# A change to a kernel

A Trainium2 kernel in raw Bass. Each change is traced through the code before it is run; then its result is given, and at the end why.

## The inputs

From the reference program:

~~~python
D_MODEL = 1024
BATCH = 1
SEQ = 128
DEPTH = 1
DEC_BATCH = 1
DEC_SEQ = 2048
PAST_LEN = 128
GRID_W = 64
D_HYENA = 512
D_RET = 512
N_RET_HEADS = 4
RET_HEAD_DIM = D_RET // N_RET_HEADS
RET_CHUNK = 128
SHORT_CONV = 3
FILTER_EMB = 33
FILTER_HIDDEN = 64
N_EXPERTS = 16
EC_CAPACITY_FACTOR = 2
D_EXPERT = 1024
ROPE_BASE = 10000.0
EPS = 1e-6
IN_COLS = 3 * D_HYENA + 4 * D_RET + 2 * D_MODEL
kernel_name = "hybrid_hyena_retention_ec_dit_step"
F32 = jnp.float32
~~~

The reference program's inputs, by name, type and shape:

~~~text
x_prompt: float32 [1, 128, 1024]
x_sample: float32 [1, 2048, 1024]
state_ret_fwd: float32 [1, 1, 4, 128, 128]
state_ret_bwd: float32 [1, 1, 4, 128, 128]
c: float32 [1, 1024]
c_ctx: float32 [1024]
w_mod: float32 [1, 1024, 6144]
b_mod: float32 [1, 6144]
norm1_g: float32 [1, 1024]
w_in: float32 [1, 1024, 5632]
hy_conv_w: float32 [1, 3, 1536]
hy_conv_b: float32 [1, 1536]
hy_f_w1: float32 [1, 33, 64]
hy_f_b1: float32 [1, 64]
hy_f_freq: float32 [1, 64]
hy_f_w2: float32 [1, 64, 64]
hy_f_b2: float32 [1, 64]
hy_f_w3: float32 [1, 64, 1024]
hy_decay: float32 [1, 1024]
hy_bias: float32 [1, 512]
ret_decay_fwd: float32 [1, 4]
ret_decay_bwd: float32 [1, 4]
ret_gn_g: float32 [1, 512]
w_hy_o: float32 [1, 512, 1024]
w_ret_o: float32 [1, 512, 1024]
w_out: float32 [1, 1024, 1024]
norm2_g: float32 [1, 1024]
w_router: float32 [1, 1024, 16]
w_e_gate: float32 [1, 16, 1024, 1024]
w_e_up: float32 [1, 16, 1024, 1024]
w_e_down: float32 [1, 16, 1024, 1024]
norm_f_g: float32 [1024]
~~~

## The kernel

This version passes the check below. Parts that the changes do not touch are left out, as marked.

~~~python
import numpy as np
import concourse.bass as bass
from concourse import mybir
from contextlib import ExitStack
F32 = mybir.dt.float32
I32 = mybir.dt.int32
BF16 = mybir.dt.bfloat16
F32R = mybir.dt.float32r
ALU = mybir.AluOpType
ACT = mybir.ActivationFunctionType
AX = mybir.AxisListType
P = 128
DM = 1024
KT = DM // P
LAT, CTX = 2048, 128
NLAT = LAT // P
# ... lines 17 to 21 left out
NE, CAP, CCAP = 16, 2 * LAT // 16, 2 * CTX // 16
# ... lines 23 to 26 left out
GRID_W = 64
class Steps:
    def __init__(self, sem, steps):
        self.sem = sem
# ... lines 31 to 34 left out
    def at(self, rnd, step):
        return (rnd + 2) * self.k + self.steps.index(step) + 1
    def inc(self, step):
        assert self.steps[self.next % self.k] == step, (self.steps[self.next % self.k], step)
        self.next += 1
        return self.sem, 1
# ... lines 41 to 54 left out
def makers(nc, ctx, s, phase):
    sb = lambda n, sh, dt=F32: ctx.enter_context(nc.sbuf_tensor(f"{phase}_{n}", sh, dt))
    pb = lambda n, sh: ctx.enter_context(nc.psum_tensor(f"{phase}_{n}", sh, F32))
    def sem(n):
        s["own"].append(s["stack"].enter_context(nc.semaphore(f"{phase}_{n}")))
        return s["own"][-1]
# ... lines 61 to 64 left out
        for sem in each if isinstance(each, list) else [each]:
            sp.sem_inc(sem, HAD)
def retire(sp, s):
    for sem in s["last"]:
# ... lines 69 to 71 left out
def constants():
    f8 = np.float64
    c = {}
    c["ident"] = np.eye(P)
    def position_features(pos, L):
        t = pos / (L - 1)
        ang = (2 * np.pi * pos / L)[:, None] * np.linspace(1e-4, 15, 16)[None, :]
        return np.concatenate([t[:, None], np.cos(ang), -np.sin(ang)], axis=1).T, t
    n2, j = np.meshgrid(np.arange(N2), np.arange(K1), indexing="ij")
    ahead, behind = (32 * j + n2).ravel().astype(f8), (LAT - 32 * j - n2).ravel().astype(f8)
    zf, tf = position_features(ahead, LAT)
    zb, tb = position_features(behind, LAT)
    cf, ctf = position_features(np.arange(CTX, dtype=f8), CTX)
    cb, ctb = position_features(CTX - np.arange(CTX, dtype=f8), CTX)
# ... lines 86 to 91 left out
    n1, k1 = np.arange(P)[:, None], np.arange(K1)[None, :]
    ph = -2 * np.pi * n1 * (k1 + 0.5) / P
    f1 = np.stack([np.cos(ph), np.sin(ph)], axis=2).reshape(P, P)
    f1[64:] *= -1.0
    c["f1"] = f1
    up = np.zeros((P, 2, P))
    up[:64, 0], up[64:, 1] = f1[:64], f1[:64]
    c["f1u"] = up.reshape(P, 2 * P)
    n2, k2 = np.arange(N2), np.arange(N2)
    tg = np.zeros((PAIRS, P, 384))
    for p in range(PAIRS):
        for b in range(2):
            kk = 2 * p + b
            ph = -2 * np.pi * (n2[:, None] * (kk + 0.5) / 4096 + n2[:, None] * k2[None, :] / N2)
# ... lines 106 to 115 left out
    n1, k1 = np.arange(K1)[None, :], np.arange(K1)[:, None]
    ph = 2 * np.pi * n1 * (k1 + 0.5) / P
    c["f2"] = (np.stack([np.cos(ph), -np.sin(ph)], axis=1) * (2.0 / 4096)).reshape(P, K1)
    n, k = np.arange(256)[:, None], np.arange(P)[None, :]
    ph = -2 * np.pi * n * (k + 0.5) / 256
    cc = np.concatenate([np.cos(ph), np.sin(ph)], 1)
    cc[128:] *= -1.0
    c["cf"] = np.concatenate([cc[:128], cc[128:]], 1)
    ph = 2 * np.pi * np.arange(P)[None, :] * (np.arange(P)[:, None] + 0.5) / 256
    c["ci"] = np.concatenate([np.cos(ph), -np.sin(ph)], 1) * (2.0 / 256)
    inv = 10000.0 ** (-np.arange(32) / 32.0)
    pos = np.arange(LAT)
    ar, ac = (pos // GRID_W)[:, None] * inv, (pos % GRID_W)[:, None] * inv
    cos = np.concatenate([np.cos(ar), np.cos(ar), np.cos(ac), np.cos(ac)], 1)
    sin = np.concatenate([-np.sin(ar), np.sin(ar), -np.sin(ac), np.sin(ac)], 1)
    cos = np.concatenate([cos, np.ones((CTX, P))])
    sin = np.concatenate([sin, np.zeros((CTX, P))])
    c["rope"] = np.concatenate([cos, sin, cos * HD ** -0.5, sin * HD ** -0.5], 1).reshape(NT, P, 512)
    j, i = np.arange(P)[:, None], np.arange(P)[None, :]
    c["dist"] = np.concatenate([np.maximum(i - j, 0), np.maximum(j - i, 0),
                                np.broadcast_to(i + 1, (P, P)), np.broadcast_to(P - i, (P, P))], 1)
    c["expo"] = np.concatenate([P - 1 - j, j], 1)
    q = np.arange(P)
# ... lines 139 to 144 stand in the diff
TWO_PI_A, TWO_PI_B = 6.28125, 1.93500518798828125e-3
TWO_PI_C = 2 * np.pi - TWO_PI_A - TWO_PI_B
ROUND = 1.5 * 2.0 ** 23
def phase_filters(nc, d, s):
    CH, WB = 12, 3
    CHUNKS = [(512 * b, min(512, TOK - 512 * b)) for b in range(5)]
    with ExitStack() as ctx:
        sb, pb, sem, counted = makers(nc, ctx, s, "filters")
        wm = sb("wm", [P, WB, KT, 512])
        cond = sb("cond", [P, KT, 2])
# ... lines 155 to 158 left out
        parts = sb("parts", [P, 2, 512])
# ... lines 160 to 169 left out
        f1 = sb("f1", [P, P])
# ... lines 171 to 189 left out
        PM, VM = counted("pe_mod", ["parts"]), counted("dve_mod", ["parts"])
# ... lines 191 to 199 left out
        with nc.Block() as block:
            @block.sync
            def _(sp):
# ... lines 203 to 206 left out
                for h, (r1, r2) in enumerate(((0, 0), (33, 64))):
# ... lines 208 to 213 left out
                for dst, src in ((w3, "f_w3"), (negt, "negt"), (f1, "f1"), (cf, "cf"), (bias0, "hy_bias")):
                    sp.dma_start(dst[:], d[src]).then_inc(ld, 16)
# ... lines 216 to 221 left out
                sp.dma_start(s["ident"][:], d["ident"]).then_inc(lc, 16)
                def chunk(t):
                    if t >= WB:
                        sp.wait_ge(PM.sem, PM.at(t - WB, "parts"))
# ... lines 226 to 244 left out
            def _(pe):
                for steps in (PL, PM, PR, PT, PS):
                    steps.give(pe)
                def layer(n, w, src):
# ... lines 249 to 252 left out
                    pe.matmul(pa[:, b, 0:m], w[:], src[:, at:at + m], start=True, stop=True).then_inc(*PL.inc("z"))
                def mod_parts(t):
                    pe.wait_ge(wld[t % WB], 16 * (t // WB + 1))
                    pe.wait_ge(VM.sem, VM.at(t - 2, "parts"))
# ... lines 257 to 260 left out
                    mm.then_inc(*PM.inc("parts"))
                def mod_row(t):
                    pe.wait_ge(VM.sem, VM.at(t, "parts"))
                    pe.wait_ge(VR.sem, VR.at(t - 1, "row"))
                    pe.matmul(pmt[0:2, :], sel[:], parts[:, t % 2, :], start=True, stop=True).then_inc(*PR.inc("row"))
# ... lines 266 to 314 left out
            def _(act):
# ... lines 316 to 329 left out
                def sine(n):
# ... lines 331 to 336 left out
                    for h in range(2):
                        rows = slice(64 * h, 64 * h + 64)
                        if b < 4:
                            to = hid2[rows, 8 * b:8 * b + 8, 64 * h:64 * h + 64]
# ... lines 341 to 371 left out
            def _(v):
# ... lines 373 to 379 left out
                v.tensor_tensor(fb[:], fcol[:, 0:3:2], fcol[:, 1:2].broadcast_to([P, 2]), ALU.mult).then_inc(bar, 1)
                def reduced(n):
# ... lines 382 to 384 left out
                    v.tensor_scalar(r, a, float(1 / (2 * np.pi)), ROUND, ALU.mult, ALU.add).then_inc(*VL.inc("r"))
                    v.wait_ge(VL.sem, VL.at(n, "r"))
                    v.tensor_scalar(r, r, -ROUND, None, ALU.add).then_inc(*VL.inc("q"))
                    v.wait_ge(VL.sem, VL.at(n, "q"))
                    v.scalar_tensor_tensor(a, r, -TWO_PI_A, a, ALU.mult, ALU.add).then_inc(*VL.inc("a"))
                    v.wait_ge(VL.sem, VL.at(n, "a"))
                    v.scalar_tensor_tensor(a, r, -TWO_PI_B, a, ALU.mult, ALU.add).then_inc(*VL.inc("b"))
                    v.wait_ge(VL.sem, VL.at(n, "b"))
                    v.scalar_tensor_tensor(r, r, -TWO_PI_C, a, ALU.mult, ALU.add).then_inc(*VL.inc("c"))
                    v.wait_ge(VL.sem, VL.at(n, "c"))
                    v.tensor_scalar(a, r, 3.1415925, -3.1415925, ALU.min, ALU.max).then_inc(*VL.inc("m"))
                def mod_parts(t):
                    v.wait_ge(PM.sem, PM.at(t, "parts"))
                    v.wait_ge(PR.sem, PR.at(t - 2, "row"))
                    v.tensor_copy(parts[:, t % 2, :], pm[:, t % 2, :]).then_inc(*VM.inc("parts"))
                def mod_row(t):
                    v.wait_ge(PR.sem, PR.at(t, "row"))
                    cut = slice(512 * t, 512 * t + 512)
                    v.tensor_tensor(mrow[:, cut], pmt[0:2, :], bmod[:, cut], ALU.add).then_inc(*VR.inc("row"))
                def taps_of(t):
# ... lines 405 to 414 left out
                    v.tensor_tensor(taps[0:1, t % 2, :], taps[0:1, t % 2, :], bias0[:], ALU.add).then_inc(*VT.inc("taps"))
# ... lines 416 to 482 left out
    sb = lambda n, sh, dt=F32: ctx.enter_context(nc.sbuf_tensor(n, sh, dt))
    return {
        "own": [], "last": [], "stack": ExitStack(), "last_stack": ExitStack(),
        "ident": sb("ident", [P, P]),
        "scale1": sb("scale1", [P, KT, 2]),
        "shift1": sb("shift1", [P, KT, 2]),
        "aff": sb("aff", [P, NT, NE]),
    }
def log_decays_vector(v, lg, raw, tmp, done_a, done_v):
# ... lines 492 to 494 left out
    v.tensor_scalar(w, y, 1.0, None, ALU.add).then_inc(done_v, 1)
    v.wait_ge(done_a, 2)
    v.tensor_scalar(a, w, -1.0, 1e-30, ALU.add, ALU.max).then_inc(done_v, 1)
# ... lines 498 to 503 left out
    v.tensor_tensor(e, e, a, ALU.add).then_inc(done_v, 1)
# ... lines 505 to 514 left out
def phase_tokens(nc, d, s):
    with ExitStack() as ctx:
        sb, pb, sem, counted = makers(nc, ctx, s, "tokens")
# ... lines 518 to 548 left out
        ldw, ldc = [sem(f"ld_w{n}") for n in range(3)], sem("ld_c")
# ... lines 550 to 571 left out
        with nc.Block() as block:
            @block.sync
            def _(sp):
                had(sp, hst, qst, vst, kst, sst)
                sp.dma_start(raw[:], d["ret_decay"].partition_broadcast(P)).then_inc(ldc, 16)
                sp.dma_start(expo[:], d["expo"]).then_inc(ldc, 16)
                sp.dma_start(gn[:], d["ret_gn_g"].partition_broadcast(P)).then_inc(ldc, 16)
                sp.dma_start(state[:, 0, :], d["state_f"]).then_inc(ldc, 16)
# ... lines 580 to 622 left out
                sp.wait_ge(ldc, 64)
# ... lines 624 to 628 left out
                for h in range(2):
# ... lines 630 to 633 left out
                    sp.wait_ge(sst[h], 16 * (NLAT // 2) + HAD)
# ... lines 635 to 691 left out
            def _(act):
# ... lines 693 to 699 left out
                act.activation(dec[:], lg[:], ACT.Exp, scale=float(P)).then_inc(cs, 1)
# ... lines 701 to 752 left out
            def _(v):
# ... lines 754 to 756 left out
                v.wait_ge(ldc, 64)
                log_decays_vector(v, lg, raw, tmp, ca, cv)
                v.wait_ge(cs, 4)
                def front(t, h, cond, k):
# ... lines 761 to 763 left out
                    for m in range(KT // 2, KT):
                        v.tensor_scalar(hT[:, m, :], tp[:, P * m:P * m + P], s["scale1"][:, m, cond:cond + 1],
                                        s["shift1"][:, m, cond:cond + 1], ALU.mult, ALU.add).then_inc(*VF.inc(f"h{m}"))
# ... lines 767 to 775 left out
                def turn(t, h, k, n, name):
# ... lines 777 to 792 left out
                    v.tensor_tensor(qk[:, n, :], cosm[:], sinm[:], ALU.add).then_inc(*VB.inc(name))
# ... lines 794 to 796 left out
                def back_2(t, h, k):
# ... lines 798 to 801 left out
                    for e in range(HEADS):
# ... lines 803 to 805 left out
                        else:
                            v.wait_ge(VB.sem, VB.at(t - 1, f"s{e}"))
                            v.scalar_tensor_tensor(state[:, 1 - h, cut], state[:, h, cut], dec[:, e:e + 1],
                                                   pq[2][:, cut], ALU.mult, ALU.add).then_inc(*VB.inc(f"s{e}"))
# ... lines 810 to 829 left out
            def _(g):
                GB.give(g)
                g.wait_ge(cs, 4)
                g.wait_ge(ldc, 64)
# ... lines 834 to 851 left out
def phase_hyena_in(nc, d, s):
    GR = N2 // 4
    with ExitStack() as ctx:
        sb, pb, sem, counted = makers(nc, ctx, s, "hyin")
# ... lines 856 to 864 left out
        f1 = sb("f1u", [P, 2 * P])
# ... lines 866 to 883 left out
        ldc = sem("ld_hyc")
# ... lines 885 to 893 left out
        with nc.Block() as block:
            @block.sync
            def _(sp):
                had(sp, xst, cst, ust)
                sp.dma_start(conv[:], d["conv"].rearrange("i p z k -> p i z k")).then_inc(ldc, 16)
                sp.dma_start(f1[:], d["f1u"]).then_inc(ldc, 16)
# ... lines 900 to 926 left out
            def _(pe):
                PS.give(pe)
                pe.wait_ge(ldc, 32)
                def block_of(i, h, k):
# ... lines 931 to 967 left out
                    pe.transpose(pt[:, 0, 0:P], u[:, LAT:TOK], s["ident"][:]).then_inc(*PS.inc("TC"))
# ... lines 969 to 973 left out
            def _(act):
                AS.give(act)
                AW.give(act)
                act.wait_ge(ldc, 32)
# ... lines 978 to 1009 left out
                for m in range(len(PIECES)):
                    act.wait_ge(hld[m % 4], 16 * (m // 4 + 1))
                    src, at = piece(m)
                    act.activation(at(hh), src, ACT.Copy).then_inc(h_act, 1)
# ... lines 1014 to 1018 left out
            def _(v):
                VS.give(v)
                VW.give(v)
                v.wait_ge(ldc, 32)
# ... lines 1023 to 1028 left out
                def block_of(i):
                    def convolve(m):
                        v.wait_ge(AS.sem, AS.at(i, f"c{m}"))
                        for step, (tap, off) in (("a", (0, 0)), ("b", (2, 2))):
                            if step == "b":
                                v.wait_ge(VS.sem, VS.at(i, f"a{m}"))
                            v.scalar_tensor_tensor(c[:, m % 2, 1:ZW - 1], z[:, off:off + ZW - 2],
                                                   conv[:, take(i, 1), m, tap], c[:, m % 2, 1:ZW - 1],
                                                   ALU.mult, ALU.add).then_inc(*VS.inc(f"{step}{m}"))
# ... lines 1038 to 1060 left out
                for m in range(len(PIECES)):
                    v.wait_ge(h_act, m + 1)
                    src, at = piece(m)
                    v.tensor_tensor(at(hl), src, at(hh).bitcast(F32), ALU.subtract).then_inc(h_dve, 1)
# ... lines 1065 to 1070 left out
def phase_spectrum(nc, d, s):
    SL = 4
    LOOP = PAIRS - SL
    with ExitStack() as ctx:
        sb, pb, sem, counted = makers(nc, ctx, s, "spectrum")
# ... lines 1076 to 1102 left out
        with nc.Block() as block:
# ... lines 1104 to 1126 left out
            def _(pe):
# ... lines 1128 to 1142 left out
                def back(t, m):
                    pe.wait_ge(VS.sem, VS.at(t, "a1"))
# ... lines 1145 to 1188 left out
def phase_hyena_out(nc, d, s):
    with ExitStack() as ctx:
        sb, pb, sem, counted = makers(nc, ctx, s, "hyout")
# ... lines 1192 to 1200 left out
        pr = sb("pr", [P, 4, 512])
        yc = sb("yc", [P, CB, P])
        py = pb("py", [P, 4, 512])
        pc = pb("pc", [P, 3, 512])
        ldc, stc = sem("ld_c4"), sem("st_c4")
# ... lines 1206 to 1210 left out
        with nc.Block() as block:
            @block.sync
            def _(sp):
                had(sp, st)
                for dst, src in ((uc[:], d["uctx"]), (kc[:], d["cspec"].rearrange("a p c -> p a c")), (cf[:], d["cf"]),
                                 (ci[:], d["ci"]), (f2[:], d["f2"]),
                                 (xc[:], d["x2"][:, :, LAT + 2:LAT + 2 + CTX].rearrange("i p c -> p i c"))):
                    sp.dma_start(dst, src).then_inc(ldc, 16)
# ... lines 1219 to 1237 left out
            def _(pe):
                PS.give(pe)
                pe.wait_ge(ldc, 96)
# ... lines 1241 to 1259 left out
            def _(v):
                VS.give(v)
                v.wait_ge(cpe, 1)
                v.wait_ge(ldc, 96)
                for n, (r, k) in enumerate(((0, 0), (1, 1), (0, 1), (1, 0))):
                    v.tensor_tensor(pr[:, n, :], pc[:, r, :], kc[:, k, :], ALU.mult).then_inc(cdv, 1)
                v.wait_ge(cdv, 4)
                v.tensor_tensor(pr[:, 0, :], pr[:, 0, :], pr[:, 1, :], ALU.subtract).then_inc(cdv, 1)
                v.wait_ge(cdv, 5)
                v.tensor_tensor(pr[:, 1, :], pr[:, 2, :], pr[:, 3, :], ALU.add).then_inc(cdv, 1)
# ... lines 1270 to 1282 left out
def phase_retention(nc, d, s):
    SL = 4
    LOOP = 12
    with ExitStack() as ctx:
        sb, pb, sem, counted = makers(nc, ctx, s, "retention")
# ... lines 1288 to 1313 left out
        ldc = sem("ld_c5")
# ... lines 1315 to 1336 left out
        with nc.Block() as block:
            @block.sync
            def _(sp):
                had(sp, st)
                sp.dma_start(raw[:], d["ret_decay"].partition_broadcast(P)).then_inc(ldc, 16)
                sp.dma_start(dist[:].rearrange("p a b -> p (a b)"), d["dist"]).then_inc(ldc, 16)
                sp.dma_start(back_state[:, 0, :], d["state_b"]).then_inc(ldc, 16)
                def load(r, m, k):
                    t = chunk(r)
                    context = isinstance(r, int) and r == NLAT
                    if not (isinstance(r, int) and r < SL):
                        sp.wait_ge(PO.sem, PO.at(r - SL, "o"))
                        sp.wait_ge(VB.sem, VB.at(r - SL, "y"))
                        sp.wait_ge(GB.sem, GB.at(r - SL, "sum"))
# ... lines 1351 to 1366 left out
            def _(pe):
# ... lines 1368 to 1370 left out
                pe.wait_ge(ldc, 48)
# ... lines 1372 to 1379 left out
                def outputs(r, m):
# ... lines 1381 to 1385 left out
                    if not context:
                        pe.wait_ge(GB.sem, GB.at(r - 1, "sum"))
# ... lines 1388 to 1418 left out
            def _(act):
# ... lines 1420 to 1423 left out
                act.wait_ge(ldc, 48)
                act.activation(dec[:], lg[:], ACT.Exp, scale=float(P)).then_inc(cs, 1)
# ... lines 1426 to 1454 left out
            def _(v):
                VF.give(v)
                VB.give(v)
                v.wait_ge(ldc, 48)
# ... lines 1459 to 1463 left out
                for e in range(HEADS):
                    v.scalar_tensor_tensor(mask[:, e, :], dist[:, 1, :], lg[:, 4 + e:5 + e], mask[:, e, :],
                                           ALU.mult, ALU.add).then_inc(cv, 1)
                v.wait_ge(ca, 3)
                v.tensor_tensor(mask[:], mask[:], s["ident"][:].unsqueeze(1).broadcast_to([P, HEADS, P]), ALU.add)\
# ... lines 1469 to 1505 left out
            def _(g):
# ... lines 1507 to 1509 left out
                g.wait_ge(ldc, 48)
# ... lines 1511 to 1518 left out
                def state(r, m, k):
                    h = m % 2
                    g.wait_ge(GB.sem, GB.at(r - 1, "sum"))
# ... lines 1522 to 1527 left out
                    g.tensor_tensor(back_state[:, 1 - h, :], back_state[:, 1 - h, :], kvb[:, m, :], ALU.add)\
                     .then_inc(*GB.inc("sum"))
# ... lines 1530 to 1537 left out
def phase_merge(nc, d, s):
    HC = KT // 2
    ROUNDS = 2 * len(SPANS)
    with ExitStack() as ctx:
        sb, pb, sem, counted = makers(nc, ctx, s, "merge")
# ... lines 1543 to 1555 left out
        py = pb("py6", [P, 2, 2, 512])
# ... lines 1557 to 1576 left out
        with nc.Block() as block:
            @block.sync
            def _(sp):
# ... lines 1580 to 1596 left out
                def projections(c):
                    if c >= HC:
                        sp.wait_ge(PS.sem, PS.at(4, f"yr{c - HC}"))
                    for j, src in enumerate(("w_hy_o", "w_ret_o")):
                        sp.dma_start(wy[:, c % HC, j], d[src][:, :, P * c:P * c + P]).then_inc(wld[c % HC], 16)
# ... lines 1602 to 1610 left out
                for r in range(ROUNDS):
                    half, b = r // 5, r % 5
# ... lines 1613 to 1615 left out
                    for c in range(HC):
# ... lines 1617 to 1621 left out
                        sp.dma_start(d["merged"][:, HC * half + c, at:at + n], m[:, c % 2, 0:n]).then_inc(st[c % 2], 16)
# ... lines 1623 to 1630 left out
            def _(pe):
                PS.give(pe)
                def body(r, half, h, k, n):
                    for c in range(HC):
                        p = c % 2
                        pe.wait_ge(w_dve, HC * half + c + 1)
# ... lines 1637 to 1645 left out
                        pe.wait_ge(wld[c], 32 * (half + 1))
                        if c == 0:
                            pe.wait_ge(yld[h], k * 32 + (64 * half + 32) if h < 2 else 32)
# ... lines 1649 to 1726 left out
def phase_out(nc, d, s):
    LOOP = NLAT - 2
    with ExitStack() as ctx:
        sb, pb, sem, counted = makers(nc, ctx, s, "out")
# ... lines 1731 to 1739 left out
        ml = sb("mT_low", [P, 2, KT, P], F32R)
# ... lines 1741 to 1753 left out
        pr = pb("pr", [P, NE])
# ... lines 1755 to 1769 left out
        with nc.Block() as block:
            @block.sync
            def _(sp):
# ... lines 1773 to 1780 left out
                def stores(t, h, k, more):
                    at, ahead = (t * P, (t + 2) * P) if isinstance(t, int) else (sp.snap(t * P), sp.snap((t + 2) * P))
# ... lines 1783 to 1864 left out
            def _(act):
# ... lines 1866 to 1886 left out
                def router(t, h):
                    act.wait_ge(VR.sem, VR.at(t, "mx"))
                    act.activation(ex[:, h, :], pr[:], ACT.Exp, bias=mx[:, h:h + 1], accum_out=sm[:, h:h + 1])\
                       .then_inc(*AR.inc("ex"))
                front(0, 0, 0)
                for j, (c, k) in enumerate(PIECES):
# ... lines 1893 to 1896 left out
                with act.Fori(0, LOOP // 2, 1) as i:
# ... lines 1898 to 1905 left out
            def _(v):
                VB.give(v)
                v.memset(eps[:], EPS).then_inc(cv, 1)
                def front(t, h):
                    v.wait_ge(AF.sem, AF.at(t, "high"))
                    v.tensor_tensor(ml[:, h].rearrange("p a b -> p (a b)"), mT[:, h].rearrange("p a b -> p (a b)"), mh[:, h].rearrange("p a b -> p (a b)").bitcast(F32),
# ... lines 1912 to 1915 left out
                for j, (c, k) in enumerate(PIECES):
# ... lines 1917 to 1921 left out
                v.scalar_tensor_tensor(scale[:], scale[:], 1.0, gn[:].unsqueeze(1).broadcast_to([P, 2, DM]),
                                       ALU.add, ALU.mult).then_inc(cv, 1)
                v.wait_ge(cv, 2)
                def back(t, h, k, n, more):
# ... lines 1926 to 1929 left out
                    v.tensor_tensor(x[:, h, :], x[:, h, :], t1[:], ALU.add).then_inc(*VB.inc("x"))
# ... lines 1931 to 1937 left out
                    v.tensor_tensor(row[:, h, 0:DM], row[:, h, 0:DM], shift[:, n, :], ALU.add).then_inc(*VB.inc("h2"))
# ... lines 1939 to 1943 left out
                def router(t, h):
                    v.wait_ge(PR.sem, PR.at(t, "r"))
                    v.tensor_reduce(mx[:, h:h + 1], pr[:], AX.X, ALU.max, negate=True).then_inc(*VR.inc("mx"))
# ... lines 1947 to 1949 left out
                    v.tensor_scalar(s["aff"][:, take(t, 1), :].squeeze(1) if isinstance(t, int) else
                                    s["aff"][:, take(t, 1), :], ex[:, h, :], sm[:, h:h + 1], None, ALU.mult)\
                     .then_inc(*VR.inc("aff"))
# ... lines 1953 to 1955 left out
                with v.Fori(0, LOOP // 2, 1) as i:
# ... lines 1957 to 1959 left out
                for t in range(LOOP + 1, NT + 1):
                    if t < NT:
                        back(t, t % 2, t // 2, int(t == NLAT), t + 2 < NT)
                    router(t - 1, (t - 1) % 2)
SLOTS = CAP + CCAP
GROUPS = [(0, P), (P, P), (CAP, CCAP)]
STREAM = ["g0", "u0"] + sum([[f"g{f}", f"u{f}", f"d{f - 1}"] for f in range(1, KT)], []) + [f"d{KT - 1}"]
NS = len(STREAM)
LEAD = 2
RINGS = {"gu": 4, "d": 4}
STAGES = {"gu": 4, "d": KT}
CUT = DM // 4
def place(name):
    return ("d", int(name[1])) if name[0] == "d" else ("gu", 2 * int(name[1]) + (name[0] == "u"))
def named(kind, n):
# ... lines 1975 to 1981 stand in the diff
        wh = {kind: sb(f"w_high_{kind}", [P, RINGS[kind], DM], F32R) for kind in RINGS}
        wl = {kind: sb(f"w_low_{kind}", [P, RINGS[kind], DM], F32R) for kind in RINGS}
# ... lines 1984 to 1993 stand in the diff
        below = sb("below", [P, NLAT, CAP], BF16)
        below_c = sb("below_c", [P, CCAP], BF16)
        ones = sb("ones", [P, 1], BF16)
        ids = sb("ids", [P, 2, 3], I32)
        sids = sb("sids", [P, 2, 3], I32)
        vals = sb("vals", [P, 2, 3])
        xs = sb("xg", [P, 3, ROW])
        xh = sb("xT_high", [P, 2, KT, SLOTS], F32R)
        xl = sb("xT_low", [P, 2, KT, SLOTS], F32R)
        act_g = sb("act_g", [P, SLOTS])
        full = sb("full", [P, 2, CAP])
        full_c = sb("full_context", [P, KT, CCAP])
        hh = sb("hid_high", [P, 2, CAP], F32R)
        hl = sb("hid_low", [P, 2, CAP], F32R)
        warm = sb("silu_first", [P, 1])
# ... lines 2009 to 2028 stand in the diff
        Q1 = counted("pe_route", ["prob", "above", "ahead", "slots", "pos"])
        PW = counted("pe_stream", STREAM + ["context"])
        PI = counted("pe_ids", ["ids"])
        PX = counted("pe_xT", [f"x{k}" for k in range(KT)])
        PD = counted("pe_dn", [f"d{n}" for n in range(4)])
        AW, VW = counted("act_high", STREAM), counted("dve_low", STREAM)
        AG = counted("act_g", [f"g{f}" for f in range(KT)])
        AX, VX = (counted(f"{n}_xT", [f"x{k}" for k in range(KT)]) for n in ("act", "dve"))
        VG = counted("dve_hid", [f"{n}{f}" for f in range(KT) for n in "mcl"])
        AH = counted("act_hid", [f"h{f}" for f in range(KT)])
        AC = counted("act_ctx", [f"c{j}" for j in range(4)])
        VM = counted("dve_below", [f"m{n}" for n in range(NLAT)] + ["mc"])
# ... lines 2041 to 2043 left out
        LOOP = NE - 2
        def experts(eng, body):
            with eng.Fori(0, LOOP // 2, 1) as i:
                for h in range(2):
                    body(i * 2 + h, h, i, True, True)
            for e in range(LOOP, NE):
                body(e, e % 2, e // 2, e + 1 < NE, e + 2 < NE)
        def ahead(e, at):
            return (e, at) if at < NS else (e + 1, at - NS)
        def back(e, kind, n):
            return (e, named(kind, n)) if n >= 0 else (e - 1, named(kind, n + COUNT[kind]))
# ... lines 2055 to 2060 stand in the diff
                    sp.dma_start(gate2[:, n, :], d["mod"][n:n + 1, 5 * DM:6 * DM].partition_broadcast(P)).then_inc(ldc, 16)
                def loads(e):
                    for at, name in enumerate(STREAM):
                        kind, n = place(name)
                        j = n % STAGES[kind]
                        r, freed = back(e, kind, n - STAGES[kind])
                        sp.wait_ge(VW.sem, VW.at(r, freed))
                        if kind == "d":
                            sp.wait_ge(PW.sem, PW.at(r, "context"))
                        sp.dma_start(raw[kind][:, j:j + 1, :], d["w_stream"][take(e * NS + at, 1)].rearrange("e p c -> p e c"))\
                          .then_inc(rld[kind][j], 16)
                with sp.Fori(0, NE, 1) as e:
                    loads(e)
                sp.wait_ge(PW.sem, PW.at(NE - 1, "context"))
                retire(sp, s)
            @block.tensor
            def _(pe):
                for steps in (PW, PI, PX, PD):
# ... lines 2079 to 2095 stand in the diff
                    mm = pe.transpose(pr[:, 1, P * n:P * n + P], scan[:, n, :], s["ident"][:])
                mm.then_inc(*Q1.inc("pos"))
                pe.wait_ge(R1.sem, R1.at(0, "ones"))
                def index(e):
                    pe.wait_ge(VM.sem, VM.at(e, "mc"))
                    pe.wait_ge(VI.sem, VI.at(e - 1, "i2"))
                    for half in range(2):
                        for n in range(NLAT):
                            pe.matmul(pi[:, half:half + 1], below[:, n, P * half:P * half + P], ones[:],
                                      start=(n == 0), stop=(n == NLAT - 1))
                    pe.matmul(pi[0:CCAP, 2:3], below_c[:], ones[:], start=True, stop=True).then_inc(*PI.inc("ids"))
                def turn(q, to):
                    for n, (at, m) in enumerate(GROUPS):
                        mm = pe.transpose(to[:, at:at + m], xs[0:m, n, P * q:P * q + P], s["ident"][0:m, 0:m])
# ... lines 2110 to 2115 left out
                def column(e, h, f, name, to):
# ... lines 2117 to 2119 left out
                    for q in range(KT):
                        cut = slice(P * q, P * q + P)
                        mm = product(pe, to[:, 0:SLOTS], (high[:, w, cut], low[:, w, cut]), (xh[:, h, q, :], xl[:, h, q, :]),
# ... lines 2123 to 2140 left out
                def down_context(e):
                    pe.wait_ge(AC.sem, AC.at(e - 1, "c3"))
                    for f in range(KT):
                        for c in range(4):
                            mm = pe.matmul(pcx[32 * c:32 * c + CCAP, 0:CUT], full_c[:, f, :], raw["d"][:, f, CUT * c:CUT * c + CUT],
# ... lines 2146 to 2151 left out
                for q in range(KT):
                    turn(q, bank[:, q, :])
# ... lines 2154 to 2176 left out
            def _(act):
# ... lines 2178 to 2188 left out
                def splits(e, f, more):
                    for at in range(3 * f + LEAD, 3 * f + LEAD + 3):
                        if at < NS or more:
                            r, to = ahead(e, at)
                            yield r, to
                def turned(e, h, q, src):
                    act.wait_ge(PX.sem, PX.at(e, f"x{q}"))
                    act.activation(xh[:, h, q, :], src[:, 0:SLOTS], ACT.Copy).then_inc(*AX.inc(f"x{q}"))
                for at in range(LEAD):
                    split(0, at)
                for q in range(KT):
                    turned(0, 0, q, bank[:, q, :])
                def body(e, h, k, one, two):
                    act.activation(warm[:], s["ident"][:, 0:1], ACT.Silu)
                    for f in range(KT):
                        todo = list(splits(e, f, one))
                        for r, to in todo[0:2]:
                            split(r, to)
                        act.wait_ge(PW.sem, PW.at(e, f"g{f}"))
                        act.wait_ge(VG.sem, VG.at(e, f"c{f - 1}") if f else VG.at(e - 1, f"c{KT - 1}"))
                        act.activation(act_g[:], pg[:, 0:SLOTS], ACT.Silu).then_inc(*AG.inc(f"g{f}"))
# ... lines 2210 to 2213 left out
                        for r, to in todo[2:3]:
                            split(r, to)
# ... lines 2216 to 2222 left out
                    for c in range(4):
                        act.activation(ye[0:CCAP, 2, CUT * c:CUT * c + CUT], pcx[32 * c:32 * c + CCAP, 0:CUT], ACT.Copy)\
                           .then_inc(*AC.inc(f"c{c}"))
                experts(act, body)
            @block.vector
            def _(v):
                for steps in (VG, VM, VI, VX, VK, VD, VW):
                    steps.give(v)
                for steps in (R0, RB, R1):
                    steps.give(v)
                v.memset(arr[:], 0.0).then_inc(*R0.inc("zero"))
                v.wait_ge(R0.sem, R0.at(0, "zero"))
                lat = s["aff"][:, 0:NLAT, :].rearrange("p (g b) e -> p b e g", b=2)
# ... lines 2236 to 2261 stand in the diff
                    v.tensor_scalar(parts(over, n), parts(prob, n), t(n), 0.0, ALU.is_gt, ALU.add,
                                    accum_out=cnt[:, n:n + 1]).then_inc(*R1.inc(name))
                v.wait_ge(Q1.sem, Q1.at(0, "above"))
                v.tensor_tensor(need[:], caps[:], pi[:, 0:2], ALU.subtract).then_inc(*R1.inc("need"))
                for n, name in enumerate(("tl", "tc")):
                    v.tensor_scalar(parts(tie, n), parts(prob, n), t(n), None, ALU.is_equal).then_inc(*R1.inc(name))
                flat = lambda a, n: a[:].rearrange("p a b -> p (a b)")[:, 0:256] if n == 0 else a[:, 2, :]
                def running(src, a, b):
                    for n in range(2):
                        v.tensor_tensor_scan(flat(scan, n), flat(src, n), flat(src, n), 0.0, ALU.add, ALU.bypass)\
                         .then_inc(*R1.inc(f"{a}{n}"))
                    done(f"{a}1")
                    for n in range(2):
                        v.tensor_copy(ends[:, n:n + 1], scan[:, 1 + n, P - 1:P]).then_inc(*R1.inc(f"{b}{n}"))
                done("tc")
                running(tie, "s", "e")
                v.wait_ge(Q1.sem, Q1.at(0, "ahead"))
                v.tensor_tensor(need[:], need[:], pi[:, 0:2], ALU.subtract).then_inc(*R1.inc("lim"))
# ... lines 2280 to 2284 left out
                v.tensor_tensor(tie[:], tie[:], over[:], ALU.add).then_inc(*R1.inc("sel"))
                done("sel")
                running(tie, "p", "f")
                v.wait_ge(Q1.sem, Q1.at(0, "slots"))
                v.tensor_copy(need[:], pi[:, 0:2]).then_inc(*R1.inc("off"))
                done("off")
                for n in range(2):
                    v.tensor_scalar(flat(scan, n), flat(scan, n), need[:, n:n + 1], None, ALU.add)\
                     .then_inc(*R1.inc(f"q{n}"))
                v.wait_ge(Q1.sem, Q1.at(0, "pos"))
                v.tensor_copy(pos[:].rearrange("p a b -> p (a b)"), pr[:, 1, 0:3 * P]).then_inc(*R1.inc("pos"))
                v.memset(ones[:], 1.0).then_inc(*R1.inc("ones"))
                done("ones")
                def passed(e, n):
                    g, b = n // 2, n % 2
                    v.tensor_scalar(below[:, n, :], slot[:], pos[:, b, take(e * 8 + g, 1)], None, ALU.is_ge)\
                     .then_inc(*VM.inc(f"m{n}"))
                def passed_context(e):
                    v.tensor_scalar(below_c[:], slot[:, 0:CCAP], pos[:, 2, take(e * 8, 1)], None, ALU.is_ge)\
                     .then_inc(*VM.inc("mc"))
                def numbers(e, h, k):
# ... lines 2306 to 2308 left out
                    v.tensor_copy(ids[:, h, 0:2], pi[:, 0:2]).then_inc(*VI.inc("i0"))
                    v.tensor_scalar(ids[0:CCAP, h, 2:3], pi[0:CCAP, 2:3], float(LAT), None, ALU.add)\
# ... lines 2311 to 2318 left out
                def turned(e, h, q, src):
                    v.wait_ge(AX.sem, AX.at(e, f"x{q}"))
                    v.tensor_tensor(xl[:, h, q, :], src[:, 0:SLOTS], xh[:, h, q, :].bitcast(F32), ALU.subtract)\
                     .then_inc(*VX.inc(f"x{q}"))
                def keep(e, h):
# ... lines 2324 to 2327 left out
                    v.tensor_copy(sids[0:CCAP, h, 2:3], ids[0:CCAP, h, 2:3]).then_inc(*VK.inc("s2"))
                    v.tensor_copy(vals[:, h, 0:2], xs[:, 0:2, take(e + DM, 1)].rearrange("p a b -> p (a b)"))\
                     .then_inc(*VK.inc("v0"))
                    v.tensor_copy(vals[0:CCAP, h, 2:3], xs[0:CCAP, 2, take(e + DM, 1)]).then_inc(*VK.inc("v2"))
                for n in range(NLAT):
# ... lines 2333 to 2336 left out
                for n in range(NLAT):
# ... lines 2338 to 2341 left out
                for q in range(KT):
                    turned(0, 0, q, bank[:, q, :])
                keep(0, 0)
                numbers(1, 1, 0)
                def body(e, h, k, one, two):
                    for f in range(KT):
# ... lines 2348 to 2365 left out
                        v.tensor_tensor(full[:, f % 2, :], pu[:, 0:CAP], act_g[:, 0:CAP], ALU.mult).then_inc(*VG.inc(f"m{f}"))
                        v.tensor_tensor(full_c[:, f, :], pu[:, CAP:SLOTS], act_g[:, CAP:SLOTS], ALU.mult).then_inc(*VG.inc(f"c{f}"))
# ... lines 2368 to 2392 left out
            def _(g):
# ... lines 2394 to 2410 left out
                def body(e, h, k, one, two):
# ... lines 2412 to 2416 left out
                    for n, (at, m) in enumerate(GROUPS):
                        g.indirect_dma_start(d["xacc"], bass.IndirectOffsetOnAxis(ap=sids[0:m, h, n:n + 1], axis=0),
                                             ye[0:m, n, :], None, compute_op=ALU.add).then_inc(sc[h], 16)
# ... lines 2420 to 2422 left out
                for h in range(2):
                    g.wait_ge(sc[h], 48 * NE // 2)
def phase_final(nc, d, s):
    SL = 4
    with ExitStack() as ctx:
        sb, pb, sem, counted = makers(nc, ctx, s, "final")
# ... lines 2429 to 2434 left out
        ldc, cv = sem("ld_cf"), sem("consts_f")
# ... lines 2436 to 2444 left out
        with nc.Block() as block:
            @block.sync
            def _(sp):
# ... lines 2448 to 2454 left out
                sp.dma_start(gf[:], d["norm_f_g"].partition_broadcast(P)).then_inc(ldc, 16)
# ... lines 2456 to 2465 left out
                sp.wait_ge(VS.sem, VS.at(NLAT, "y"))
                sp.dma_start(d["y_prompt"], y[:, 0]).then_inc(st[0], 16)
                for m in range(SL):
                    sp.wait_ge(st[m], 16 * (NLAT // SL + (m == 0)) + HAD)
# ... lines 2470 to 2483 left out
            def _(v):
                VS.give(v)
                v.memset(eps[:], EPS).then_inc(cv, 1)
                v.wait_ge(ldc, 16)
# ... lines 2488 to 2528 left out
~~~

## The check

Each version is built for the chip and then run in the instruction-level simulator with its race detector on. The run must end, and the outputs must be finite and agree with the reference within bounds. A version can fail by a data race, a semaphore race, a deadlock, NaN or inf, wrong values, a read of memory that it has not written, or a refusal by the build. The simulator fills memory that was never written with NaN and refuses most reads of bytes that still belong to an earlier tile. The race detector takes semaphore waits and drains, with what follows from them, as order. Queue order serves between TensorE's matmuls and transposes, except in the row-tile case below; on another engine it does not order a compute instruction's write after an earlier compute instruction's read, whatever the distance. It also counts as data races, when nothing orders them, two engines on one PSUM bank and 32-partition quadrant, reads included; two matmuls from different row tiles of one tiling mode into one bank and quadrant; and two Pool instructions in which different Q7 cores both read or both write the same 16 partitions, the cores being counted from each operand's start partition. A wait on an engine's compute instruction covers its earlier compute instructions. Most reads of SBUF or PSUM bytes last written under another tensor's name are refused, padding included.

## Change 1, to the kernel above

~~~diff
--- before.py
+++ after.py
@@ -139,6 +139,7 @@
     c["seg"] = np.concatenate([(q[:, None] // 8 == q[None, :] // 8), (q[:, None] // 8 == q[None, :] // 8) &
                                (q[:, None] < q[None, :])], 1)
     c["sel"] = (q[:, None] % 32 == np.arange(2)[None, :])
+    c["band"] = (q[:, None] // CCAP == np.arange(8)[None, :])
     c["caps"] = np.broadcast_to(np.array([CAP, CCAP]), (P, 2))
     c["slot"] = np.broadcast_to(np.arange(CAP), (P, CAP))
     return {k: np.ascontiguousarray(v, dtype=np.float32) for k, v in c.items()}
@@ -1975,7 +1976,7 @@
     return f"d{n}" if kind == "d" else f"{'gu'[n % 2]}{n // 2}"
 COUNT = {"gu": 2 * KT, "d": KT}
 def phase_experts(nc, d, s):
-    BITS = 30
+    DIGITS = 15
     with ExitStack() as ctx:
         sb, pb, sem, counted = makers(nc, ctx, s, "experts")
         raw = {kind: sb(f"w_raw_{kind}", [P, STAGES[kind], DM]) for kind in STAGES}
@@ -1984,10 +1985,14 @@
         caps = sb("caps", [P, 2])
         slot = sb("slot", [P, CAP])
         thr = sb("thr", [P, 2], I32)
-        cand = sb("cand", [P, 2], I32)
-        bit = sb("bit", [P, 2], I32)
-        cnt = sb("cnt", [P, 2])
-        met = sb("met", [P, 2], I32)
+        cand = sb("cand", [P, 2, 3], I32)
+        bit = sb("bit", [P, 2, 3], I32)
+        cnt = sb("cnt", [P, 6])
+        met = sb("met", [P, 2, 3])
+        digit = sb("digit", [P, 2])
+        step = sb("step", [P, 2], I32)
+        band = sb("band", [P, 8])
+        few = sb("few", [P, CCAP])
         need = sb("need", [P, 2])
         pos = sb("pos", [P, 3, P])
         ends = sb("ends", [P, 2])
@@ -2009,20 +2014,21 @@
         ye = sb("ye", [P, 3, DM])
         arr, prob, over, tie, scan = (ye[:].rearrange("p a b -> p (a b)")[:, 3 * P * n:3 * P * n + 3 * P]
                                       .rearrange("p (a b) -> p a b", b=P) for n in range(5))
+        spread, passing = (ye[:].rearrange("p a b -> p (a b)")[:, 17 * P + P * n:18 * P + P * n] for n in range(2))
         seg = ye[:].rearrange("p a b -> p (a b)")[:, 15 * P:17 * P]
         gate2 = sb("gate2", [P, 2, DM])
         bank = pb("bank9", [P, 8, 512])
         pg, pu, pd, pcx, px = bank[:, 0, :], bank[:, 1, :], bank[:, 2:6, :], bank[:, 6, :], bank[:, 7, :]
-        pr, pi = bank[:, 2:4, :], bank[:, 7, SLOTS:SLOTS + 4]
-        ldc = sem("ld_c9")
+        pr, pi = bank[:, 2:4, :], bank[:, 7, SLOTS:SLOTS + 8]
+        ldc, ldb = sem("ld_c9"), sem("ld_band")
         rld = {kind: [sem(f"ld_raw_{kind}{j}") for j in range(STAGES[kind])] for kind in STAGES}
         ga = sem("gather")
         sc = [sem(f"added{h}") for h in range(2)]
         pc = sem("pool_spare")
         CG, CP = counted("pool_gather", ["carry"]), counted("pool_add", ["before", "added"])
         spare = sb("spare9", [P, 4])
-        R0 = counted("dve_arrange", ["zero", "a0", "a1", "ac", "prob", "thr", "bit"])
-        RB = counted("dve_bits", ["cand", "cl", "cc", "met", "bit", "thr"])
+        R0 = counted("dve_arrange", ["zero", "a0", "a1", "ac", "as", "prob", "few", "thr", "bit"])
+        RB = counted("dve_bits", ["cand", "bit", "count", "ml", "mc", "step", "thr"])
         R1 = counted("dve_slots", ["gl", "gc", "need", "tl", "tc", "s0", "s1", "e0", "e1", "lim", "k0", "k1",
                                           "sel", "p0", "p1", "f0", "f1", "off", "q0", "q1", "pos", "ones"])
         QB = counted("pe_bits", ["sum"])
@@ -2055,6 +2061,7 @@
         with nc.Block() as block:
             @block.sync
             def _(sp):
+                sp.dma_start(band[:], d["band"]).then_inc(ldb, 16)
                 for dst, src in ((seg, d["seg"]), (caps[:], d["caps"]), (slot[:], d["slot"])):
                     sp.dma_start(dst, src).then_inc(ldc, 16)
                 for n in range(2):
@@ -2079,17 +2086,17 @@
                     steps.give(pe)
                 for steps in (QB, Q1):
                     steps.give(pe)
-                pe.wait_ge(R0.sem, R0.at(0, "ac"))
+                pe.wait_ge(R0.sem, R0.at(0, "as"))
                 for n in range(3):
-                    mm = pe.transpose(pr[:, 0, P * n:P * n + P], arr[:, n, :], s["ident"][:])
-                mm.then_inc(*Q1.inc("prob"))
+                    pe.transpose(pr[:, 0, P * n:P * n + P], arr[:, n, :], s["ident"][:])
+                pe.transpose(pr[:, 0, 3 * P:4 * P], spread, s["ident"][:]).then_inc(*Q1.inc("prob"))
                 pe.wait_ge(ldc, 80)
-                with pe.Fori(0, BITS, 1) as i:
-                    pe.wait_ge(RB.sem, RB.at(i, "cc"))
-                    pe.matmul(pi[:, 0:2], seg[:, 0:P], cnt[:], start=True, stop=True).then_inc(*QB.inc("sum"))
-                for name, ready, half, src in (("above", "gc", 0, cnt), ("ahead", "e1", 1, ends), ("slots", "f1", 1, ends)):
+                for i in range(DIGITS):
+                    pe.wait_ge(RB.sem, RB.at(i, "count"))
+                    pe.matmul(pi[:, 0:6], seg[:, 0:P], cnt[:], start=True, stop=True).then_inc(*QB.inc("sum"))
+                for name, ready, half, src in (("above", "gc", 0, cnt[:, 0:2]), ("ahead", "e1", 1, ends[:]), ("slots", "f1", 1, ends[:])):
                     pe.wait_ge(R1.sem, R1.at(0, ready))
-                    pe.matmul(pi[:, 0:2], seg[:, P * half:P * half + P], src[:], start=True, stop=True)\
+                    pe.matmul(pi[:, 0:2], seg[:, P * half:P * half + P], src, start=True, stop=True)\
                       .then_inc(*Q1.inc(name))
                 pe.wait_ge(R1.sem, R1.at(0, "q1"))
                 for n in range(3):
@@ -2236,26 +2243,41 @@
                 for b in range(2):
                     v.tensor_copy(arr[:, b, :].rearrange("p (e g) -> p e g", g=8), lat[:, b]).then_inc(*R0.inc(f"a{b}"))
                 v.tensor_copy(arr[:, 2, 0:P:8], s["aff"][:, NLAT, :]).then_inc(*R0.inc("ac"))
+                v.wait_ge(ldb, 16)
+                v.tensor_tensor(spread.rearrange("p (e g) -> p e g", g=8), s["aff"][:, NLAT, :].unsqueeze(2).broadcast_to([P, NE, 8]),
+                                band[:].unsqueeze(1).broadcast_to([P, NE, 8]), ALU.mult).then_inc(*R0.inc("as"))
                 v.wait_ge(Q1.sem, Q1.at(0, "prob"))
                 v.tensor_copy(prob[:].rearrange("p a b -> p (a b)"), pr[:, 0, 0:3 * P]).then_inc(*R0.inc("prob"))
+                v.tensor_reduce(few[:], pr[:, 0, 3 * P:4 * P].rearrange("p (g t) -> p t g", g=8), mybir.AxisListType.X, ALU.add)\
+                 .then_inc(*R0.inc("few"))
                 v.memset(thr[:], 0).then_inc(*R0.inc("thr"))
-                v.memset(bit[:], 1 << (BITS - 1)).then_inc(*R0.inc("bit"))
+                for j in range(3):
+                    mm = v.memset(bit[:, :, j:j + 1], (j + 1) << (2 * DIGITS - 2))
+                mm.then_inc(*R0.inc("bit"))
                 v.wait_ge(R0.sem, R0.at(0, "bit"))
                 v.wait_ge(ldc, 80)
                 parts = lambda a, n: a[:, 0:2, :] if n == 0 else a[:, 2, :]
-                with v.Fori(0, BITS, 1) as i:
+                passed_l, passed_c = over[:, 0:2, :], passing[:, 0:CCAP]
+                for i in range(DIGITS):
                     v.wait_ge(RB.sem, RB.at(i - 1, "thr"))
-                    v.tensor_tensor(cand[:], thr[:], bit[:], ALU.bitwise_or).then_inc(*RB.inc("cand"))
+                    v.tensor_tensor(cand[:], thr[:].unsqueeze(2).broadcast_to([P, 2, 3]), bit[:], ALU.bitwise_or)\
+                     .then_inc(*RB.inc("cand"))
                     v.wait_ge(RB.sem, RB.at(i, "cand"))
-                    for n, name in enumerate(("cl", "cc")):
-                        v.tensor_scalar(parts(over, n), parts(prob, n), cand[:, n:n + 1].bitcast(F32), 0.0, ALU.is_ge,
-                                        ALU.add, accum_out=cnt[:, n:n + 1]).then_inc(*RB.inc(name))
+                    v.tensor_single_scalar(bit[:], bit[:], 2, ALU.logical_shift_right).then_inc(*RB.inc("bit"))
+                    for n, (src, to) in enumerate(((parts(prob, 0), passed_l), (few[:], passed_c))):
+                        for j in range(3):
+                            mm = v.tensor_scalar(to, src, cand[:, n, j:j + 1].bitcast(F32), 0.0, ALU.is_ge, ALU.add,
+                                                 accum_out=cnt[:, 3 * n + j:3 * n + j + 1])
+                    mm.then_inc(*RB.inc("count"))
                     v.wait_ge(QB.sem, QB.at(i, "sum"))
-                    v.tensor_tensor(met[:], pi[:, 0:2], caps[:], ALU.is_ge).then_inc(*RB.inc("met"))
-                    v.wait_ge(RB.sem, RB.at(i, "met"))
-                    v.tensor_single_scalar(bit[:], bit[:], 1, ALU.logical_shift_right).then_inc(*RB.inc("bit"))
-                    v.copy_predicated(thr[:], met[:], cand[:]).then_inc(*RB.inc("thr"))
-                v.wait_ge(RB.sem, RB.at(BITS - 1, "thr"))
+                    for n, (name, cap) in enumerate((("ml", CAP), ("mc", CCAP))):
+                        v.tensor_scalar(met[:, n, :], pi[:, 3 * n:3 * n + 3], float(cap), 0.0, ALU.is_ge, ALU.add,
+                                        accum_out=digit[:, n:n + 1]).then_inc(*RB.inc(name))
+                    v.wait_ge(RB.sem, RB.at(i, "mc"))
+                    v.tensor_scalar(step[:], digit[:], float(1 << (2 * (DIGITS - 1 - i))), None, ALU.mult).then_inc(*RB.inc("step"))
+                    v.wait_ge(RB.sem, RB.at(i, "step"))
+                    v.tensor_tensor(thr[:], thr[:], step[:], ALU.bitwise_or).then_inc(*RB.inc("thr"))
+                v.wait_ge(RB.sem, RB.at(DIGITS - 1, "thr"))
                 t = lambda n: thr[:, n:n + 1].bitcast(F32)
                 done = lambda name: v.wait_ge(R1.sem, R1.at(0, name))
                 for n, name in enumerate(("gl", "gc")):
~~~

### Trace

1. The hunks in order.
 - `constants` adds `band`, [128, 8].
 - `BITS = 30` becomes `DIGITS = 15`.
 - `cand` and `bit` grow to [P, 2, 3]. `cnt` grows to six columns. `met` becomes fp32 [P, 2, 3]. `digit`, `step`, `band` and `few` are new.
 - `spread` and `passing` are views of `ye`, `pi` widens to 8 columns, and semaphore `ldb` is new. R0 has 9 steps and RB has 7.
 - Sync loads `band`. TensorE does a fourth transpose into `pr[:, 0, 3P:4P]` and a python loop of 15 matmuls of 6 columns.
 - Vector builds `spread` and `few`, then runs a base-4 search in place of the binary one.

2. Views of `ye`. `ye` has 3 * 1024 = 3072 = 24P elements per partition. The five arrays take 0:15P, `seg` 15P:17P, `spread` 17P:18P and `passing` 18P:19P. Nothing overlaps, and every access is under `ye`'s name.

3. PSUM. `pr` is `bank[:, 2:4]`. Its first half, bank 2, takes columns 0:512, so the fourth transpose ends exactly at the bank's end. `SLOTS` = 256 + 16 = 272, so `pi` is columns 272:280 of bank 7. The sum matmul writes 6 of them. Vector reads `pr` only after `Q1.at(0, "prob")`, whose increment sits on the last transpose. TensorE then writes bank 7, a different bank from the one Vector is reading.

4. Who writes `band` and `spread` before they are read? `sp.dma_start(band[:], d["band"]).then_inc(ldb, 16)` writes the first and `v.wait_ge(ldb, 16)` precedes its read. `spread` is fully written by the "as" instruction, and TensorE waits `R0.at(0, "as")`, which also covers a0, a1 and ac. How `d` obtains the constant is in left-out lines.

5. Values of `few`. Row (e, g), column p of the transpose holds `aff[p, e]` if p // 16 == g and 0 otherwise. The view `p (g t) -> p t g` reduced over g gives `few[(e,g), t] = aff[16g+t, e]`, shape [P, 16]. Adding zeros is exact. The eight rows of an expert are summed by `seg[:, 0:P]`, so columns 3:6 of `pi` hold the whole context count.

6. Step counts. R0 is issued as zero, a0, a1, ac, as, prob, few, thr, bit, which is the list. RB is issued as cand, bit, count, ml, mc, step, thr, also the list. With k = 7, `RB.at(-1, "thr")` = 7 + 7 = 14 = 2k. For i = 0 cand is 15 and count 17; for i = 7 count is 9*7+3 = 66; for i = 14 thr is 16*7+7 = 119. QB has k = 1, so sum i is i + 3, once per trip. TensorE waits count i and Vector waits sum i; neither precedes its producer, so there is no cycle.

7. Digits. At i = 0 `bit` is 1, 2, 3 << 28, each exact in fp32. `cand = thr | bit`, then `bit` shifts by 2, reaching 1, 2, 3 at i = 14. The counts fall as the candidate grows, so the number of candidates with count >= cap is the digit. `step` = digit * 4^(14-i); the largest is 3 * 2^28 = 805306368, exact in fp32 and within int32. OR-ing it into clear bits of `thr` reproduces the 30-bit threshold.

8. Operand legality. `cand[:, n, j:j+1].bitcast(F32)` is a [P, 1] scalar. ml and mc take a single PSUM tensor with immediate scalars and write SBUF. The bitwise OR has both inputs and its output in int32. The accumulator form `ALU.is_ge, ALU.add` matches the removed cl and cc lines. All inputs start at partition 0, so the quadrant hang condition in the Trainium skill's Vector engine page does not arise.

9. Are reads followed by writes ordered on Vector? `bit` is read by cand and rewritten after the wait on `RB.at(i, "cand")`. `cand` is read by six comparisons; its rewrite follows `QB.at(i, "sum")`, which follows count i. `cnt` is read by the matmul, and its rewrite follows the same wait. `digit` and `step` are each behind the waits on step and thr. `thr` is read by cand and rewritten after later waits. The next sum matmul overwrites `pi` after count i+1, which is later on Vector than mc i. All of these close.

10. Do the comparison outputs collide? The loop is
 `for j in range(3): mm = v.tensor_scalar(to, src, cand[:, n, j:j+1].bitcast(F32), ..., accum_out=cnt[:, 3 * n + j:3 * n + j + 1])`.
 For n = 0, `to` is `over[:, 0:2, :]` for j = 0, 1 and 2. For n = 1, it is `passing[:, 0:CCAP]` three times. The `cnt` columns 0 to 5 are distinct, but the main outputs are not: three instructions write the same 256 columns of `ye` on all partitions, and three more the same 16.

11. What lies between those writes? Nothing: the first wait after `RB.at(i, "cand")` is `QB.at(i, "sum")`, past all six, and the single increment `mm.then_inc(*RB.inc("count"))` is on the sixth. There is no drain either. The detector takes waits and drains as order, and among compute instructions queue order is granted only between TensorE's matmuls and transposes, the row-tile case apart. The removed lines wrote `over[:, 0:2]` and `over[:, 2]`, disjoint, with a semaphore chain between trips. The kernel's own `arr` memset is followed by `v.wait_ge(R0.sem, R0.at(0, "zero"))` before the copies that overwrite part of it. The Trainium skill's Vector page describes a pipeline flush between Vector operations and warns that it is not a data-visibility fence. So the j = 0 and j = 1 writes of `over` are two unordered writes at i = 0. Nobody reads these bytes before gl rewrites them after the final thr wait, so values would not suffer.

12. Remaining places. The three `bit` memsets write disjoint columns. ml and mc write disjoint halves of `met` and different `digit` columns. "above" reads `cnt[:, 0:2]`, written by gl and gc after the last sum. `over[:, 2]` is now first written by gc, before any read. SBUF growth is under 300 bytes per partition, and the printed tensors of this phase come to about 203 KB against 212,992 bytes, apart from the unprinted width `ROW`.

13. Weighing. The arithmetic, counts, PSUM and operands hold. The one finding is the repeated scratch output of the comparisons, met in the first digit on every schedule. The remaining doubt is whether the detector treats a same-queue Vector write after a write as ordered; the stated rule grants that only to TensorE. The forecast is a data race on `ye` through `over[:, 0:2, :]`.

Verdict before the run: it fails with a data race (chance of passing: 35 in 100).

### Result

The version failed with a data race.

~~~text
RaceCondition: Single-core race (core 0)
WRITE(experts_ye) without proper synchronization with prior op WRITE(experts_ye) which is DVE instruction #1385, but this WRITE is only synchronized with DVE instructions through #1383.
Prior Instruction I-14717 : DVE TensorScalarPtr out=[dt.float32@experts_ye_set+768:[[3072, 128], [1, 256]], dt.float32@experts_cnt_set:[[6, 128], [1, 1]]] in=[dt.float32@experts_ye_set+384:[[3072, 128], [1, 256]], dt.float32@experts_cand_set:[[6, 128], [1, 1]], 0] op0=AluOpType.is_ge reverse0=False op1=AluOpType.add reverse1=False apply_transpose=False is_tensor_scalar_addr=False is_scalar_tensor_tensor=False is_tensor_tensor_scan=False negate_second_output=False 
Current Instruction I-14718 : DVE TensorScalarPtr out=[dt.float32@experts_ye_set+768:[[3072, 128], [1, 256]], dt.float32@experts_cnt_set+1:[[6, 128], [1, 1]]] in=[dt.float32@experts_ye_set+384:[[3072, 128], [1, 256]], dt.float32@experts_cand_set+1:[[6, 128], [1, 1]], 0] op0=AluOpType.is_ge reverse0=False op1=AluOpType.add reverse1=False apply_transpose=False is_tensor_scalar_addr=False is_scalar_tensor_tensor=False is_tensor_tensor_scan=False negate_second_output=False 
~~~

## Trying a fix

Steps 10 and 11 found this. Offset 768 is `over`'s start, 6 * 128; I-14717 and I-14718 are j = 0 and 1 (`cnt`, `cnt+1`), the earlier being #1385, with order only through #1383. Each comparison needs its own scratch output, on the context side too.

~~~diff
--- before.py
+++ after.py
@@ -2258,5 +2258,6 @@
                 v.wait_ge(ldc, 80)
                 parts = lambda a, n: a[:, 0:2, :] if n == 0 else a[:, 2, :]
-                passed_l, passed_c = over[:, 0:2, :], passing[:, 0:CCAP]
+                passed_l = [a[:, 0:2, :] for a in (over, tie, scan)]
+                passed_c = [passing[:, CCAP * j:CCAP * j + CCAP] for j in range(3)]
                 for i in range(DIGITS):
                     v.wait_ge(RB.sem, RB.at(i - 1, "thr"))
@@ -2267,5 +2268,5 @@
                     for n, (src, to) in enumerate(((parts(prob, 0), passed_l), (few[:], passed_c))):
                         for j in range(3):
-                            mm = v.tensor_scalar(to, src, cand[:, n, j:j + 1].bitcast(F32), 0.0, ALU.is_ge, ALU.add,
+                            mm = v.tensor_scalar(to[j], src, cand[:, n, j:j + 1].bitcast(F32), 0.0, ALU.is_ge, ALU.add,
                                                  accum_out=cnt[:, 3 * n + j:3 * n + j + 1])
                     mm.then_inc(*RB.inc("count"))
~~~

All six outputs become disjoint: `over`, `tie` and `scan` are idle during the search, and three 16-column pieces fit `passing`. The next digit rewrites them after the `QB` wait, which follows `count`; the later `tl` and scan writes follow the final `thr` wait. No tensor, semaphore or step count is added. The remaining risk is a second fault hidden behind the first, such as in the integer threshold update or the new reduction; steps 5 to 9 argue against it. Chance of passing: 88 in 100.

The patched version passed the check.

The run confirms the diagnosis; the patched version was not run on a chip. The patch cures the fault by giving all six comparisons separate outputs, with no added wait. It gives up `tie` and `scan` as untouched space during the search, though both are rewritten before use. The message named only a pair on `over`; the context half in `passing` was mended with it, and no run tested either half alone.

## Why change 1 failed

Among compute instructions the check's rules grant queue order only between TensorE's matmuls and transposes, the row-tile case apart, so two Vector writes to the same bytes need a wait or drain between them, even when nobody reads the bytes. The removed lines were safe because `cl` and `cc` wrote disjoint parts of `over`, and the waits of each trip separated it from the next.

Only the checker objects: nothing reads those bytes of `over` before gl rewrites them, no printed line reads `passing`, and the `cnt` columns are distinct, so write order cannot change a result. The patch therefore removes a race that the check forbids and changes no computed value.

The trace in hindsight. The forecast was right, by the real cause, which steps 10 and 11 found.

Step 12 is false in "come to about 203 KB against 212,992 bytes, apart from the unprinted width `ROW`". Without `xs`, the printed tensors with the persistent ones come to about 190,600 bytes; 203 KB is reached only by counting `xs` with `ROW` near 1040. The growth, 176 bytes, is indeed under 300.

The semaphore values 14, 15, 17, 66 and 119 and the product 805306368 recount correctly. Step 13's doubt about Vector write after write is settled for the checker. Step 4 left the mapping of `d` to unprinted lines. The patched version's pass bears out that the arithmetic and counts of steps 5 to 9 hid no second fault that the check could find.

To carry over. Where Vector instructions follow each other with no wait or drain between them, check every output of each, the main output as well as the `accum_out` column: outputs that share bytes are unordered writes to this checker, even when they are discarded.
